# A change to a kernel

A Trainium2 kernel in raw Bass. Each change is traced through the code before it is run; then its result is given, and at the end why.

## The inputs

From the reference program:

~~~python
D_MODEL = 1024
BATCH = 1
SEQ = 256
DEPTH = 2
HEAD_DIM = 64
H_A = 8
KV_RANK = 128
H_IDX = 8
D_IDX = 64
TOPK_MAX = 256
H_B = 8
Q_BLOCK = 128
N_BUCKETS = 32
T5_MAX_DIST = 128
G_C = 8
CHUNK = 128
C_WIDTH = G_C * HEAD_DIM
G_D = 8
D_WIDTH = G_D * HEAD_DIM
CONV_W = 3
D_FF = 2816
N_EVEN = (DEPTH + 1) // 2
N_ODD = DEPTH // 2
ALPHA = (2.0 * DEPTH) ** 0.25
BETA = (8.0 * DEPTH) ** -0.25
LN_EPS = 1e-5
EVEN_WIDTHS = (H_A * HEAD_DIM, KV_RANK, H_IDX * D_IDX, D_IDX, H_IDX,
               H_B * HEAD_DIM, H_B * HEAD_DIM, H_B * HEAD_DIM, H_B)
ODD_WIDTHS = (C_WIDTH, C_WIDTH, D_WIDTH, D_WIDTH, D_WIDTH)
EVEN_PROJ = sum(EVEN_WIDTHS)
ODD_PROJ = sum(ODD_WIDTHS)
EVEN_MIX = H_A * HEAD_DIM + H_B * HEAD_DIM
ODD_MIX = C_WIDTH + D_WIDTH
F32 = jnp.float32
N_MIXERS = 4
GRID_W = 64
MEM_LEN = 256
NORM_EPS = 1e-6
ATT_HEADS = 16
ATT_KV_HEADS = 4
ATT_HEAD_DIM = D_MODEL // ATT_HEADS
ATT_Q_W = ATT_HEADS * ATT_HEAD_DIM
ATT_KV_W = ATT_KV_HEADS * ATT_HEAD_DIM
WINDOW = 128
def setup_inputs(seed=0):
    out = dict(first_inputs(seed))
    for name, value in second_inputs(seed + 1).items():
        if name != "x":
            out[name + "_2"] = value
    return out
def setup_inputs(seed=0):
    import zlib
    import numpy as np
    out = dict(_drawn_inputs(seed))
    spreads = {}
    factors = {'od_sgu_g': 25.086,
     'a_sink_2': 8.0,
     'b_lb_logits_2': 8.0,
     'ffn_conv_b_2': 3.322,
     'od_sgu_b': 2.695}
    for name, (base, spread) in spreads.items():
        noise = np.random.default_rng([zlib.crc32(name.encode()), seed]).standard_normal(out[name].shape)
        drawn = base * np.exp(spread * noise) if base else spread * noise
        out[name] = jnp.asarray(drawn.astype(out[name].dtype))
    for name, factor in factors.items():
        out[name] = (out[name] * factor).astype(out[name].dtype)
    return out
~~~

## The kernel

This version passes the check below. Parts that the changes do not touch are left out, as marked.

~~~python
from contextlib import ExitStack
import numpy as np
import concourse.bass as bass
from concourse import mybir
F32 = mybir.dt.float32
F32R = mybir.dt.float32r
BF16 = mybir.dt.bfloat16
I32 = mybir.dt.int32
ALU = mybir.AluOpType
ACT = mybir.ActivationFunctionType
AX = mybir.AxisListType
ALPHA = 4.0 ** 0.25
# ... lines 13 to 26 left out
        up, down = ("up1", "down1") if kind == 1 else ("up2", "down2")
# ... lines 28 to 69 left out
SCHED, FIRST, FILL = schedule()
# ... lines 71 to 85 left out
LAST = [FIRST["ev_o"] + 3, ffn_down(0, 10), FIRST["od_o"] + 3, ffn_down(1, 10),
# ... lines 87 to 94 left out
NEXT = [l + len(f) + 1 for l, f in zip(LAST, FILL)]
# ... lines 96 to 98 left out
for _name, _w in (("ident", 128), ("cmf", 128), ("tril", 128), ("m64", 256), ("ones", 256), ("m1", 512),
                  ("mbc", 64), ("cos", 256), ("sin", 256), ("rot", 128)):
# ... lines 101 to 112 left out
        self.sem, self.n = sem, 0
    def up(self):
        self.n += 1
        return self.sem
# ... lines 117 to 130 left out
def program(nc, T, out):
    with ExitStack() as ctx:
        pe, ve, ac, po, sp = nc.tensor, nc.vector, nc.scalar, nc.gpsimd, nc.sync
        def sem(name):
            return ctx.enter_context(nc.semaphore("s_" + name))
        def mark(name):
            return Mark(sem(name))
        def sb(name, shape, dt=F32):
            return ctx.enter_context(nc.sbuf_tensor(name, shape, dt))
        raw = [sb(f"raw{i}", [128, 2048]) for i in range(NRAW)]
        whi = [sb(f"whi{i}", [128, 2048], F32R) for i in range(NSPLIT)]
        wlo = [sb(f"wlo{i}", [128, 2048], F32R) for i in range(NSPLIT)]
        XS = sb("XS", [128, 8, 512], F32R)
        MS = sb("MS", [128, 12, 512], F32R)
        xn = sb("xn", [128, 2, 1024])
        yb = sb("yb", [128, 2, 1024])
        gb = sb("gb", [128, 2, 1024])
        cc = sb("cc", [128, NCC])
        pc = sb("pc", [128, NPC])
        cb = sb("cb", [128, 384], BF16)
        st = sb("st", [128, 64])
        nw = sb("nw", [128, 32])
        lb = sb("lb", [128, 48])
        gp = sb("gp", [128, 1024])
        ar = sb("ar", [128, ARENA])
        bank = [ctx.enter_context(nc.psum_tensor(f"ps{i}", [128, 512], F32)) for i in range(8)]
        accs = [[bank[0], bank[1]], [bank[2], bank[3]]]
        skew = nc.dram_tensor("scr_bias", (8, 128 * 384), F32, kind="Internal").ap()
        pre = nc.dram_tensor("scr_pre", (4, 1024), F32, kind="Internal").ap()
        mhalf = st[:, 60:61]
        gb2 = gb[:, :, :].rearrange("p a d -> p (a d)")
        MEM = ar[:, ARENA - 2048:ARENA].rearrange("p (k t) -> p k t", k=8)
        MK = [ar[:, a:a + 1024] for a in (8240, 10306)]
        MV = [ar[:, a + 1024:a + 2048] for a in (8240, 10306)]
        def C(name, rows=128):
            a, b = CC[name]
            return cc[0:rows, a:b]
        def col(name, i=0, rows=128):
            a = PC[name][0] + i
            return pc[0:rows, a:a + 1]
        ident = C("ident")
        identb, cmb, cmb2 = cb[:, 0:128], cb[:, 128:256], cb[:, 256:384]
        d_mem = [sem(f"d_mem{i}") for i in range(2)]
        d_pc, d_id, d_oh, d_cc, d_cb = sem("d_pc"), sem("d_id"), sem("d_oh"), sem("d_cc"), sem("d_cb")
        d_x = [sem(f"d_x{i}") for i in range(2)]
# ... lines 176 to 181 stand in the diff
        dv, aa, pp = mark("dv"), mark("aa"), mark("pp")
        m_sq, m_rw, m_tp, m_ev = mark("m_sq"), mark("m_rw"), mark("m_tp"), mark("m_ev")
        f_out, v_out = mark("f_out"), mark("v_out")
        b_row, b_out = mark("b_row"), mark("b_out")
        x_tp, x_hi, x_lo = mark("x_tp"), mark("x_hi"), mark("x_lo")
        cb_in = mark("cb_in")
        half = mark("half")
        nv, nr, ly, tp = mark("nv"), mark("nr"), mark("ly"), mark("tp")
        xh, xs0, xs1, xr, sq = mark("xh"), mark("xs0"), mark("xs1"), mark("xr"), mark("sq")
        g_tp, g_cp = mark("g_tp"), mark("g_cp")
        ms_hi, ms_lo = mark("ms_hi"), mark("ms_lo")
        a_sc, a_mx, a_ex, a_nm, a_tn, a_va = (mark("a_" + k) for k in ("sc", "mx", "ex", "nm", "tn", "va"))
        a_pt = [mark("a_pt0"), mark("a_pt1")]
        def load(m):
            name, i, w, _ = SCHED[m]
            o = m - NRAW
            if o >= 0:
                if o not in PLACE:
                    sp.wait_ge(w_done, DONE[o])
                else:
                    if POOLT[o]:
                        sp.wait_ge(w_lo_p, LOP[o])
                    if not POOLT[o] or SHARED[o]:
                        sp.wait_ge(w_lo_v, LOV[o])
            if m == 0:
                sp.dma_start(raw[0][:, 0:1024], T[name][i][:, 0:1024]).then_inc(d_w0, 16)
                sp.dma_start(raw[0][:, 1024:2048], T[name][i][:, 1024:2048]).then_inc(w_land[0], 16)
                return
            sp.dma_start(raw[m % NRAW][:, 0:w], T[name][i]).then_inc(w_land[m % NRAW], 16)
        def landed(engine, m):
            engine.wait_ge(w_land[m % NRAW], 16 * (m // NRAW + 1))
        def parts_of(m):
            return whi[PLACE[m] % NSPLIT], wlo[PLACE[m] % NSPLIT]
        def high_part(m):
            if m in PLACE:
                p, w = PLACE[m], SCHED[m][2]
                if m == 0:
                    ac.wait_ge(d_w0, 16)
                    for c in (slice(0, 512), slice(512, 1024)):
                        ac.activation(whi[0][:, c], raw[0][:, c], ACT.Copy).then_inc(w_hi0)
                    landed(ac, 0)
# ... lines 223 to 258 left out
        def dve_weights(m):
            while ahead["dve"] <= min(m, NTILE - 1):
                low_part_dve(ahead["dve"])
                ahead["dve"] += 1
        def sp_weights(m):
            while ahead["sp"] <= min(m, NTILE - 1):
                load(ahead["sp"])
                ahead["sp"] += 1
# ... lines 267 to 275 left out
        def project(m, o, ready=None, blocks=(0, 1)):
            some = blocks[:SCHED[m][2] // 1024]
            hi = high(m)
            for i in some:
                d = o[:, 256 * i:256 * i + 256]
                for k in range(8):
                    if ready and i == 0:
                        ready(k)
                    c = slice(1024 * i + 128 * k, 1024 * i + 128 * k + 128)
                    pe.matmul(d, hi[:, c], XS[:, k, 0:256], start=(k == 0 and i == some[0]), stop=False)
                    pe.matmul(d, hi[:, c], XS[:, k, 256:512], start=False, stop=False)
            lo = low(m)
            for i in some:
                d = o[:, 256 * i:256 * i + 256]
                for k in range(8):
                    c = slice(1024 * i + 128 * k, 1024 * i + 128 * k + 128)
                    last = pe.matmul(d, lo[:, c], XS[:, k, 0:256], start=False, stop=(k == 7 and i == some[-1]))
            if blocks[-1] == 1:
                last.then_inc(w_done)
# ... lines 295 to 308 left out
        def project_first(o):
# ... lines 310 to 322 left out
            project(0, o, blocks=(1,))
# ... lines 324 to 441 left out
        def norm_pe(n):
            if n == 0:
                pe.transpose(bank[7][0:32, 0:128], pc[:, PC["rg"][0]:PC["rg"][1]], ident).then_inc(g_tp.up())
            rows = xn if n < 3 else yb
            for tt in range(2):
                for f, i, j in CUTS[n][tt]:
                    fill_pe(n, f, i, j)
                for q in range(2):
# ... lines 450 to 454 left out
                    for i in range(4):
                        k = 4 * q + i
                        last = pe.transpose(o[:, 128 * i:128 * i + 128], rows[:, tt, 128 * k:128 * k + 128], ident)
# ... lines 458 to 586 left out
        def norm_dve(n):
# ... lines 588 to 590 left out
            elif n == 3:
                layer_norm_dve(n, 0)
                dve_weights(NEXT[n])
# ... lines 594 to 600 left out
            elif n == 6:
# ... lines 602 to 607 left out
                dve_weights(NEXT[n] + 1)
# ... lines 609 to 616 left out
            dve_weights(NEXT[n] + 1)
        def norm_act(n):
# ... lines 619 to 628 left out
            elif n == 6:
# ... lines 630 to 635 left out
                act_weights(NEXT[n] + 1)
# ... lines 637 to 642 left out
            if n < 7:
                xs_act(n, 0)
                if n == 5:
                    act_weights(NEXT[n] + 1)
                xs_act(n, 1)
                fill_act(n)
                act_weights(NEXT[n] + 1)
        def norm_pool(n):
# ... lines 651 to 661 left out
            if n < 7:
                pool_weights(NEXT[n] + 1)
        def gains_sp(n):
# ... lines 665 to 670 left out
            src, rows = (T["c_ln"][n], 2) if n < 4 else (T["c_rg"][n - 4], 1)
            ap = bass.AP(tensor=src.tensor, offset=src.offset, ap=[[0, 128], [1, 1024 * rows]])
            sp.dma_start(gb[:, 0:rows, :].rearrange("p a d -> p (a d)"), ap).then_inc(d_gb, 16)
# ... lines 674 to 686 left out
        r_pt = mark("r_pt")
# ... lines 688 to 734 left out
        def prelude_dve():
# ... lines 736 to 741 left out
            dve_weights(1)
# ... lines 743 to 766 left out
        def prelude_sp():
# ... lines 768 to 770 left out
            sp_weights(1)
# ... lines 772 to 776 left out
            sp_weights(2)
# ... lines 778 to 780 left out
            sp.dma_start(cc[:, 128:], T["c_f32"][:, 128:]).then_inc(d_cc, 16)
            sp_weights(4)
# ... lines 783 to 858 left out
        R = Arena(ar)
# ... lines 860 to 877 left out
        e_ac, e_wi, e_ix, e_re, e_fw = mark("e_ac"), mark("e_wi"), mark("e_ix"), mark("e_re"), mark("e_fw")
        e_fz, e_ab, e_ln, e_cum, e_mb = mark("e_fz"), mark("e_ab"), mark("e_ln"), mark("e_cum"), mark("e_mb")
        e_cn, e_ct, e_qp, e_ql, e_oa, e_po = (mark("e_" + k) for k in ("cn", "ct", "qp", "ql", "oa", "po"))
# ... lines 881 to 891 left out
        def even_pe():
# ... lines 893 to 895 left out
            project(ea + 1, bank[5])
# ... lines 897 to 899 left out
            project(ea + 2, bank[6])
# ... lines 901 to 919 left out
            project(ea + 3, bank[4])
            project(ea + 4, bank[5])
            project(ea + 5, bank[6])
            pe.wait_ge(e_wi.sem, 1)
            project(ea + 6, bank[7])
# ... lines 925 to 929 left out
            project(eb, bank[4])
            pe.wait_ge(e_cum.sem, 8)
            pe.wait_ge(cb_in.sem, 1)
            for i in range(-2, 22):
# ... lines 934 to 950 left out
                if i == 0:
                    pe.wait_ge(e_ac.sem, 12)
                    project(eb + 1, bank[7])
                if i == 3:
                    pe.wait_ge(e_ac.sem, 17)
                    project(ec, bank[7])
# ... lines 957 to 1024 left out
        def even_act():
# ... lines 1026 to 1106 left out
            act_weights(NEXT[0])
        e_sc = mark("e_sc")
        def even_dve():
# ... lines 1110 to 1126 left out
            ve.wait_ge(d_cc, 16)
            ve.wait_ge(e_sc.sem, e_sc.n)
            ve.tensor_tensor(S[:, 0:128], S[:, 0:128], C("cmf"), ALU.add).then_inc(dv.up())
            ve.tensor_tensor(S[:, 256:384], S[:, 256:384], C("cmf"), ALU.add).then_inc(dv.up())
# ... lines 1131 to 1149 left out
            ve.tensor_tensor_scan(FW[z, :], C("ones", 104), FZ[z, :], 0.0, ALU.mult, ALU.add).then_inc(dv.up())
# ... lines 1151 to 1194 left out
            dve_weights(NEXT[0])
        def even_pool():
            pool_weights(NEXT[0])
        def even_sp():
            sp_weights(ea + 6)
# ... lines 1200 to 1205 left out
            sp_weights(eo + 1)
            gains_sp(0)
        R = Arena(ar)
# ... lines 1209 to 1211 left out
        f_cb, f_sm = mark("f_cb"), mark("f_sm")
        f_in, f_ga, f_cv, f_si, f_mu = mark("f_in"), mark("f_ga"), mark("f_cv"), mark("f_si"), mark("f_mu")
# ... lines 1214 to 1271 left out
        def ffn_act(k):
# ... lines 1273 to 1298 left out
            act_weights(NEXT[2 * k + 1])
# ... lines 1300 to 1331 left out
            ve.tensor_tensor(h, h, other, ALU.mult).then_inc(f_mu.up())
        def ffn_dve(k):
            dve_weights(ffn_up(k, 1) + 1)
            for j in range(22):
                t = ffn_up(k, j)
                added_dve(k, j)
                if j:
                    product_dve(k, j - 1)
                taps_dve(k, j)
                if j:
                    ms_low((j - 1) % 8, fH[(j - 1) % 3])
                dve_weights(t + 3)
                if j % 2 and j > 4:
                    dve_weights(t + 4)
            product_dve(k, 21)
            ms_low(21 % 8, fH[21 % 3])
            dve_weights(NEXT[2 * k + 1] - (k == 1))
        def ffn_pool(k):
            pool_weights(NEXT[2 * k + 1])
        def ffn_sp(k):
            sp_weights(ffn_up(k, 10) + 4)
            gains_sp(2 * k + 1)
            if k in (0, 2):
                next_gain_sp(3 if k == 0 else 5)
            sp_weights(NEXT[2 * k + 1])
        R = Arena(ar)
        VG, XC = R(1024), R(1024)
        GN, SW = R(512), R(1024)
        MSR = MS[:, :, :].rearrange("p c t -> p (c t)")
        XH, XL, WH, WL = MSR[:, 4096:5120], MSR[:, 5120:6144], MSR[:, 2048:3072], MSR[:, 3072:4096]
        SB, SP = yb[:, 0, :], yb[:, 1, 0:512].bitcast(BF16)
        SHARE = yb[:, 1, 512:513].bitcast(BF16)[:, 0:1]
        o_sp, o_sb = mark("o_sp"), mark("o_sb")
        o_sw, o_wh, o_wl, o_xh = mark("o_sw"), mark("o_wh"), mark("o_wl"), mark("o_xh")
        S1, S2, S3 = R(16), R(16), R(16)
        U = R(1024)
        GC = [R(256) for _ in range(2)]
        ZB = [R(260) for _ in range(4)]
        OY = [R(256) for _ in range(4)]
        OX = [R(256) for _ in range(2)]
        o_vg, o_u, o_sq, o_gc, o_z, o_vn = (mark("o_" + k) for k in ("vg", "u", "sq", "gc", "z", "vn"))
# ... lines 1373 to 1378 stand in the diff
            project(ot, bank[4])
            project(ot + 1, bank[5])
            filled(1)
            project(ot + 2, bank[6])
            project(ot + 3, bank[7])
            pe.wait_ge(o_u.sem, 1)
            project(ot + 4, bank[4])
            pe.wait_ge(o_u.sem, 2)
            project(ot + 5, bank[5])
            pe.wait_ge(o_wl.sem, 2)
            pe.wait_ge(o_sp.sem, 5)
            for c in range(4):
                o = bank[[6, 7, 4, 5][c]]
                pe.wait_ge(o_z.sem, c + 1)
                pe.matmul(o[:, :].rearrange("p (t n) -> p t n", t=2), SHARE.to_broadcast([128, 128]),
                          SP[:, 256 * c:256 * c + 256].unsqueeze(1).to_broadcast([128, 2, 256]), start=True, stop=False)
                w = slice(256 * c, 256 * c + 256)
                for tt in range(2):
                    d = o[:, 256 * tt:256 * tt + 256]
                    x = slice(512 * tt + 128 * c, 512 * tt + 128 * c + 128)
                    pe.matmul(d, XH[:, x], WH[:, w], start=False, stop=False)
                    pe.matmul(d, XL[:, x], WH[:, w], start=False, stop=False)
                    last = pe.matmul(d, XH[:, x], WL[:, w], start=False, stop=(tt == 1))
                last.then_inc(o_mx.up())
            for j in range(2):
                pe.wait_ge(o_x.sem, j + 1)
                project(ot + 6 + j, bank[6 + j])
            output(oo, 8, ms_ready(M0))
        def odd_act():
            act_weights(ov + 3)
            for tt in range(2):
                ac.wait_ge(w_done, DONE[ov + 1] - 1 + tt)
                ac.activation(VG[:, 512 * tt:512 * tt + 512], bank[tt][:, :], ACT.Gelu_apprx_tanh).then_inc(o_vg.up())
            for j in range(2):
                act_weights(ot + j + 2)
                ac.wait_ge(w_done, DONE[ot + j])
                ac.activation(U[:, 512 * j:512 * j + 512], bank[4 + j][:, :], ACT.Gelu_apprx_tanh).then_inc(o_u.up())
            ac.wait_ge(o_sq.sem, 1)
            ac.activation(XC, VG, ACT.Square).then_inc(o_sx.up())
            ac.wait_ge(o_sw.sem, 1)
            ac.activation(WH, SW, ACT.Copy).then_inc(o_wh.up())
            for i in range(4):
                act_weights(ot + i + 4)
                if i == 1:
                    ac.wait_ge(o_vn.sem, 1)
                    ac.activation(XH, XC, ACT.Copy).then_inc(o_xh.up())
                ac.wait_ge(w_done, DONE[ot + 2 + i])
                if i >= 2:
                    ac.wait_ge(o_z.sem, i - 1)
                ac.activation(GC[i % 2], bank[[6, 7, 4, 5][i]][:, 0:256], ACT.Copy).then_inc(o_gc.up())
            act_weights(oo)
            for c in range(4):
                ac.wait_ge(o_x.sem, c + 1)
                ms_high(c, OX[c % 2])
            for j in range(2):
                act_weights(ot + 6 + j + 2)
                for i in range(2):
                    c = 2 * j + i
                    ac.wait_ge(o_x.sem, 4 + c + 1)
                    ms_high(4 + c, OX[c % 2])
            act_weights(NEXT[2])
        def odd_dve():
            ve.wait_ge(d_sw, 16)
            ve.tensor_tensor(SW.rearrange("p (g t) -> p g t", g=8), SW.rearrange("p (g t) -> p g t", g=8),
                             C("tril").unsqueeze(1).to_broadcast([128, 8, 128]), ALU.mult).then_inc(o_sw.up())
# ... lines 1444 to 1449 stand in the diff
            ve.wait_ge(o_sp.sem, 4)
            ve.wait_ge(o_sb.sem, 1)
            ve.tensor_tensor(SB[96:128], SB[96:128], SP[96:128], ALU.subtract).then_inc(o_sb.up())
            v3 = VG.rearrange("p (g d) -> p g d", d=64)
            x3 = XC.rearrange("p (g d) -> p g d", d=64)
            ve.wait_ge(o_vg.sem, 2)
            ve.tensor_reduce(S1, v3, AX.X, ALU.add).then_inc(dv.up())
            ve.wait_ge(dv.sem, dv.n)
            ve.tensor_scalar(S1, S1, 1.0 / 64, None, ALU.mult).then_inc(dv.up())
            ve.wait_ge(dv.sem, dv.n)
            ve.tensor_tensor(v3, v3, S1.unsqueeze(2).to_broadcast([128, 16, 64]), ALU.subtract).then_inc(o_sq.up())
            dve_weights(ot + 3)
            ve.wait_ge(o_sx.sem, 1)
            ve.tensor_reduce(S2, x3, AX.X, ALU.add).then_inc(dv.up())
            ve.wait_ge(dv.sem, dv.n)
            newton(S3, S2, 1.0 / 64, LN_EPS)
            ve.tensor_tensor(x3, v3, S3.unsqueeze(2).to_broadcast([128, 16, 64]), ALU.mult).then_inc(dv.up())
            ve.wait_ge(dv.sem, dv.n)
            ve.wait_ge(d_gn, 16)
            ve.tensor_tensor(XC.rearrange("p (t d) -> p t d", t=2), XC.rearrange("p (t d) -> p t d", t=2),
                             GN.unsqueeze(1).to_broadcast([128, 2, 512]), ALU.mult).then_inc(o_vn.up())
            dve_weights(ot + 4)
            ve.wait_ge(o_wh.sem, 1)
            ve.tensor_tensor(WL, SW, WH.bitcast(F32), ALU.subtract).then_inc(o_wl.up())
            for i in range(4):
                if i < 3:
                    dve_weights(ot + 5 + i)
                if i == 1:
                    ve.wait_ge(o_xh.sem, 1)
                    ve.tensor_tensor(XL, XC, XH.bitcast(F32), ALU.subtract).then_inc(o_wl.up())
                zb, y, o = ZB[i], OY[i], bank[[6, 7, 4, 5][i]]
                w = [col("oc", 3 * i + k) for k in range(3)]
                ve.wait_ge(o_gc.sem, i + 1)
                ve.tensor_tensor(zb[:, 2:258], GC[i % 2], o[:, 256:512], ALU.mult).then_inc(o_z.up())
                ve.wait_ge(o_z.sem, i + 1)
                ve.tensor_scalar(y, zb[:, 2:258], w[2], None, ALU.mult).then_inc(dv.up())
                ve.wait_ge(dv.sem, dv.n)
                ve.scalar_tensor_tensor(y, zb[:, 1:257], w[1], y, ALU.mult, ALU.add).then_inc(dv.up())
                ve.wait_ge(dv.sem, dv.n)
                ve.scalar_tensor_tensor(y, zb[:, 0:256], w[0], y, ALU.mult, ALU.add).then_inc(dv.up())
            for c in range(4):
                if c == 2:
                    dve_weights(oo)
# ... lines 1493 to 1509 left out
            dve_weights(NEXT[2])
        def odd_pool():
# ... lines 1512 to 1522 left out
            pool_weights(NEXT[2])
        def odd_sp():
# ... lines 1525 to 1527 left out
            sp_weights(ov + 2)
            sp.wait_ge(xr.sem, xr_at(1, 1, 1))
            sp.dma_start(SB, bass.AP(tensor=T["od_sgu_b"].tensor, offset=0, ap=[[0, 128], [1, 1024]])).then_inc(d_sb, 16)
            sp_weights(oo + 1)
            gains_sp(2)
        class Cross:
            def __init__(self, m0, layer, base, ms1, pbank, vbank, s, t, P, PT, NM):
                a = (10818, 12354)[layer]
                self.MK, self.MV, self.XQ = MK[layer], MV[layer], ar[:, a:a + 1024]
                self.m0, self.layer, self.base, self.ms1 = m0, layer, base, ms1
                self.pbank, self.vbank, self.s, self.t = pbank, vbank, s, t
                self.P, self.PT, self.NM = P, PT, NM
                self.xq, self.va = mark(f"c_xq{layer}"), mark(f"c_va{layer}")
        csegs = [(0, 256), (256, 512)]
        cpairs = [(0, 0), (128, 256), (256, 128), (384, 384)]
        def cross_score(X, o, h):
            pe.wait_ge(X.xq.sem, h // 2 + 1)
            for tt in range(2):
                c = 256 * h + 128 * tt
                last = pe.matmul(o[:, 256 * tt:256 * tt + 256], X.XQ[:, c:c + 128], X.MK[:, 256 * h:256 * h + 256],
                                 start=True, stop=True)
            return last
        def cross_value(X, h, at):
            n = len(X.vbank)
            if X.layer == 0 and h in (0, 3):
                pe.wait_ge(ms_lo.sem, X.ms1 + h // 3)
            if X.layer == 1 and h >= 2:
                pe.wait_ge(ms_lo.sem, X.ms1 + h - 1)
            for s in range(2):
                last = pe.matmul(X.vbank[h % n][:, 0:256], X.MV[:, 512 * s + 128 * h:512 * s + 128 * h + 128],
                                 X.PT[at % 2][:, 256 * s:256 * s + 256], start=(s == 0), stop=(s == 1))
            last.then_inc(a_va.up())
        def cross_query_act(X, j):
            ac.wait_ge(w_done, DONE[X.m0 + j])
            ac.activation(X.XQ[:, 512 * j:512 * j + 512], X.pbank[j][:, :], ACT.Copy,
                          scale=float(np.float32(128 ** -0.5))).then_inc(X.xq.up())
        R = Arena(ar)
        KR, QR, VN = R(512), R(2048), R(512)
        wQ = [R(512) for _ in range(2)]
        wT = [R(512) for _ in range(2)]
        wP = [R(512) for _ in range(4)]
        wPT = [R(512) for _ in range(2)]
        wNM = [R(8) for _ in range(4)]
        NS = R(16)
        wS, wTB, wV = [bank[4], bank[5]], [bank[6], bank[6]], [bank[7][:, 0:256], bank[7][:, 256:512]]
        wIN = [bank[1], bank[0], bank[1], bank[0], bank[1]]
        wk, wv, wq, wp, wx, wo = (FIRST["wa_" + k] for k in "kvqpxo")
        wX = [wV[0], bank[4], bank[5], wV[1]]
        X0 = Cross(wx, 0, 16 + 16, MS0["window"] + 8, [bank[0], bank[3]], wX, wS, wTB, wP, wPT, wNM)
        QS = MS[:, 0:8, :].rearrange("p c (r t) -> p c r t", r=2)
# ... lines 1578 to 1625 stand in the diff
                    output_low(wo + k // 2, k % 2, k)
                if 0 <= i - 3 < 20:
                    if i > 3:
                        turned_pe(i - 4, WB)
                    pe.wait_ge(a_na.sem, i - 2)
                    turn_pe(i - 3, WB, wTB, wP, cpairs)
                if 0 <= i - 4 < 16 and i % 2:
                    turned_pe(i - 5, WB)
                    turned_pe(i - 4, WB)
                    window_values(i - 5)
                if 16 <= i - 4 < 20:
                    turned_pe(i - 4, WB)
                    cross_value(X0, i - 20, i - 4)
            accumulate([wo + 4, wo + 5], MS, [8, 9, 10, 11], 1024, accs, ms_ready(W0), False, True)
        wOUT = [9, 10, 12, 14, 16, 18, 20, 22]
        wREST = [9, 11, 13, 15, 17, 19, 21, 23]
        def output_high(m, j, k, base):
            hi = high(m)
            pe.wait_ge(ms_lo.sem, base + k + 1)
            for tt in range(2):
                for p in range(2):
                    x = MS[:, k, 256 * p + 128 * tt:256 * p + 128 * tt + 128]
                    for h in range(2):
                        pe.matmul(accs[tt][h][:, 0:512], x, hi[:, 1024 * j + 512 * h:1024 * j + 512 * h + 512],
                                  start=(k == 0 and p == 0), stop=False)
        def output_low(m, j, k):
            lo = low(m)
            for tt in range(2):
                sh = MS[:, k, 128 * tt:128 * tt + 128]
                for h in range(2):
                    last = pe.matmul(accs[tt][h][:, 0:512], sh, lo[:, 1024 * j + 512 * h:1024 * j + 512 * h + 512],
                                     start=False, stop=False)
            if j == 1:
                last.then_inc(w_done)
        def window_score(o, i):
            c, r, h = whead(i)
            pe.wait_ge(r_qs.sem, 2 + c // 2)
            for tt in range(2):
                t = slice(128 * tt, 128 * tt + 128)
                pe.matmul(o[:, 256 * tt:256 * tt + 256], QS[:, c, r, t], KD[:, c // 4, r, :], start=(tt == 0), stop=False)
                pe.matmul(o[:, 256 * tt:256 * tt + 256], QS[:, c, r, t], KL[:, c // 4, r, :], start=False, stop=False)
            for tt in range(2):
                d = o[:, 128:256] if tt == 0 else o[:, 256:384]
                last = pe.matmul(d, identb, cmb if tt == 0 else cmb2, start=False, stop=(tt == 1))
            return last
        def window_values(i):
            c = i // 2
            o = wV[c % 2]
            if c >= 1:
                pe.wait_ge(ms_lo.sem, W0 + c)
            for s in range(2):
                for r in range(2):
                    kvh = 2 * (c // 4) + r
                    last = pe.matmul(o[64 * r:64 * r + 64, 0:256], VN[:, 256 * s + 64 * kvh:256 * s + 64 * kvh + 64],
                                     wPT[r][:, 256 * s:256 * s + 256], start=(s == 0), stop=(s == 1))
                    if s == 1:
                        last.then_inc(a_va.up())
        def sink_of(i):
            if i >= 16:
                return None
            h = whead(i)[2]
            return col("sink", h), NS[:, h:h + 1]
        def rope_in_act(i):
            ac.wait_ge(w_done, DONE[[wk, wq, wp, wp + 1, wp + 2][i]])
            if i >= 2:
                ac.wait_ge(r_out.sem, i - 1)
            ac.activation(wQ[i % 2], wIN[i][:, :], ACT.Copy, scale=0.125 if i else 1.0).then_inc(r_in.up())
        def rope_dve(i):
            v2 = lambda ap: ap.rearrange("p (a n) -> p a n", a=2)
# ... lines 1695 to 1703 stand in the diff
            return slice(64 * r, 64 * r + 64)
        def split_act(i):
            ac.wait_ge(r_out.sem, i + 1)
            for r in range(2):
                if i == 0:
                    src = KR[head_rows(r), :].rearrange("p (j t) -> p j t", j=2)
                    ac.activation(KD[head_rows(1 - r), :, r, :], src, ACT.Copy)
                    ins = ac.activation(KD[head_rows(r), :, r, :], src, ACT.Copy)
                else:
                    src = QR[head_rows(r), 512 * i - 512:512 * i].rearrange("p (c t) -> p c t", c=2)
                    ins = ac.activation(QS[head_rows(r), 2 * i - 2:2 * i, r, :], src, ACT.Copy)
            ins.then_inc(r_qh.up())
        def split_dve(i):
            ve.wait_ge(r_qh.sem, i + 1)
            for r in range(2):
                if i == 0:
                    src = KR[head_rows(r), :].rearrange("p (j t) -> p j t", j=2)
                    ve.memset(KL[head_rows(1 - r), :, r, :].bitcast(F32), 0.0)
                    ins = ve.tensor_tensor(KL[head_rows(r), :, r, :], src, KD[head_rows(r), :, r, :].bitcast(F32), ALU.subtract)
                else:
                    src = QR[head_rows(r), 512 * i - 512:512 * i].rearrange("p (c t) -> p c t", c=2)
                    ins = ve.tensor_tensor(QS[head_rows(1 - r), 2 * i - 2:2 * i, r, :], src,
                                           QS[head_rows(r), 2 * i - 2:2 * i, r, :].bitcast(F32), ALU.subtract)
            ins.then_inc(r_qs.up())
# ... lines 1728 to 1734 stand in the diff
            act_weights(wp)
            rope_in_act(1)
# ... lines 1737 to 1751 stand in the diff
                    pair_act((i - 4) // 2, W0, wV, WB + i - 3)
# ... lines 1753 to 1766 stand in the diff
                    act_weights(wHIGH[i])
            act_weights(NEXT[4])
# ... lines 1769 to 1782 stand in the diff
                if i == 20:
                    root_of_sum_dve(19, WB, wP, wNM, sink_of(19))
                if 0 <= i < 20:
                    top_dve(i, WB, wS, wNM, csegs, sink_of(i))
                if 0 <= i - 3 < 20:
                    copy_dve(i - 3, WB, wTB, wPT, 512)
                if 0 <= i - 4 < 16 and i % 2:
                    p = (i - 4) // 2
# ... lines 1791 to 1806 stand in the diff
        R = Arena(ar)
        HV = yb
        SZ, SQ = R(512), R(512)
        SN = [R(512) for _ in range(2)]
        LF = R(514)
        QQ = [R(256) for _ in range(2)]
        GT = [R(256) for _ in range(2)]
        FL, FE = R(512), R(512)
        X1_, X2_, X3_ = R(256), R(512), R(512)
        HS = [R(512) for _ in range(2)]
        UD = R(64)
        SR, RS = R(256), R(256)
        UG = [R(256) for _ in range(2)]
        ON = [R(256) for _ in range(2)]
        AA, EG, MM = R(48), R(48), R(16)
        M32, M8, EPS = R(256), R(16), R(1)
        hPT = [R(512) for _ in range(2)]
        hNM = [R(8) for _ in range(4)]
        assert R.at <= 10306
        hP = [gb2[:, 512 * i:512 * i + 512] for i in range(4)]
        DD, PP, NN, CS = hP
        lf = LF.rearrange("p (d t) -> p d t", d=2)
        BZ, BQ = [bank[0], bank[1]], [bank[2], bank[3]]
        MAIN, DIAG, HVAL, HSUM = bank[4], bank[5], bank[6], bank[7]
        hv, hx, hw, ht, ho = (FIRST["hg_" + k] for k in "vxwto")
        HB, H0 = 36, MS0["hgrn"]
        xS, xT = [bank[6], bank[7]], [bank[4], bank[5]]
        X1 = Cross(hx, 1, 36, H0, xT, xT, xS, xT, hP, hPT, hNM)
        l_e, l_x = mark("l_e"), mark("l_x")
        h_vn, h_sz, h_sq, h_gt, h_lf = (mark("h_" + k) for k in ("vn", "sz", "sq", "gt", "lf"))
        h_di, h_de, h_fa, h_sc, h_mk = (mark("h_" + k) for k in ("di", "de", "fa", "sc", "mk"))
        h_va, h_sr, h_su, h_rs, h_ug, h_on = (mark("h_" + k) for k in ("va", "sr", "su", "rs", "ug", "on"))
        lo0 = PC["lbl"][0]
        l0, l1 = pc[:, lo0:lo0 + 16], pc[:, lo0 + 16:lo0 + 32]
        lm, e0, e1 = lb[:, 0:16], lb[:, 16:32], lb[:, 32:48]
        def at_z(h):
            return ht + 2 * h
        def at_q(h):
            return ht + 2 * h + 1
        def hgrn_pe():
            accumulate([hv], XS, [0, 1], 1024, accs, xs_half(6 - 1), True, False, halves=True)
            filled(5)
            project(hx, bank[4], xs_both(6 - 1))
            project(hx + 1, bank[5])
# ... lines 1851 to 1863 left out
            for n in range(10):
                if n < 8:
# ... lines 1866 to 1869 left out
                    project(at_z(n), BZ[n % 2])
# ... lines 1871 to 1880 left out
                if n < 8:
# ... lines 1882 to 1885 left out
                    project(at_q(n), BQ[n % 2])
# ... lines 1887 to 1940 left out
        def squares_pe(h):
# ... lines 1942 to 1944 left out
            pe.matmul(HSUM[:, 0:256], C("ones")[:, 0:128], SR, start=True, stop=True).then_inc(h_su.up())
        def hgrn_act():
# ... lines 1947 to 1950 left out
            cross_query_act(X1, 0)
            act_weights(hw + 1)
            cross_query_act(X1, 1)
# ... lines 1954 to 2019 left out
            act_weights(NEXT[6])
# ... lines 2021 to 2032 left out
        def hgrn_dve():
# ... lines 2034 to 2058 left out
            dve_weights(hw + 1)
            top_dve(0, HB, xS, hNM, csegs)
            top_dve(1, HB, xS, hNM, csegs)
            dve_weights(hw + 2)
# ... lines 2063 to 2067 left out
            dve_weights(at_z(0))
# ... lines 2069 to 2072 left out
            dve_weights(at_z(1))
            copy_dve(3, HB, xT, hPT, 512)
            dve_weights(at_q(1))
            cross_split_dve(2)
            cross_split_dve(3)
            for n in range(1, 11):
# ... lines 2079 to 2084 left out
                dve_weights(min(at_z(n + 1), LAST[6]))
# ... lines 2086 to 2100 left out
                dve_weights(min(at_q(n + 1), LAST[6]))
            dve_weights(NEXT[6])
# ... lines 2103 to 2130 left out
        def masked_dve(h):
# ... lines 2132 to 2135 left out
            ve.tensor_tensor(s, MAIN[:, :], C("m1"), ALU.mult).then_inc(dv.up())
            ve.tensor_tensor(UD, DIAG[:, 0:64], C("mbc"), ALU.mult).then_inc(h_mk.up())
# ... lines 2138 to 2168 left out
        def hgrn_pool():
# ... lines 2170 to 2177 left out
            pool_weights(NEXT[6])
        def hgrn_sp():
            sp_weights(LAST[6])
# ... lines 2181 to 2274 left out
def constants():
# ... lines 2276 to 2300 left out
    put("sin", np.tile(np.sin(ang), (4, 1)))
    rot = np.zeros((128, 128))
    for b in (0, 64):
        for i in range(32):
            rot[b + i + 32, b + i] = -1.0
            rot[b + i, b + i + 32] = 1.0
    put("rot", rot)
# ... lines 2308 to 2316 left out
def layouts(d):
# ... lines 2318 to 2322 left out
    def rows(w):
# ... lines 2324 to 2331 left out
    r["mem_v"] = np.concatenate([rows(mk[l][:, 512:]) for l in range(2)])
# ... lines 2333 to 2336 left out
    wx = np.concatenate([w, fw], axis=1)
# ... lines 2338 to 2340 left out
    r["ev_a"] = tiles(wx, span(2768) + [kd] + qi + ck + [qb[0], kb[0], qb[1], kb[1], qb[2], kb[2], qb[3]])
    r["ev_a"] = r["ev_a"][:7]
    ev_b = tiles(wx, [kb[3], qa[0], qa[1], qa[2]])
    r["ev_b"] = ev_b
    r["ev_c"] = tiles(wx, [qa[3], qa[3]])[:, :, 0:1024].copy()
    r["ev_v"] = rows(w[:, 2248:2760])
    r["ev_o"] = rows(a["ev_w_o"][0])
    r["w_uk"] = np.ascontiguousarray(a["ev_w_uk"][0].reshape(4, 2, 128, 64).transpose(1, 3, 0, 2)).reshape(128, 512)
    r["w_uv"] = np.ascontiguousarray(a["ev_w_uv"][0].transpose(1, 0, 2)).reshape(128, 512)
    for name, src, dn in (("1", "ffn_w_up", "ffn_w_down"), ("2", "ffn_w_in_2", "ffn_w_out_2")):
        r["up" + name] = np.concatenate([
            tiles(a[src][l], [c for j in range(22) for c in (span(128 * j)[0], span(2816 + 128 * j)[0])]) for l in range(2)])
        r["down" + name] = np.concatenate([rows(a[dn][l]) for l in range(2)])
    w = a["od_w_in"][0]
    u, gb_, gc, z = span(0, 4), span(1024, 4), span(1536, 4), span(2048, 4)
    r["od_v"] = rows(w[:, 512:1024])
    r["od_t"] = tiles(w, u + [c for i in range(4) for c in (gc[i], z[i])] + gb_)
    r["od_o"] = rows(a["od_w_o"][0])
# ... lines 2359 to 2364 left out
    r["wa_v"] = rows(w[:, 1280:1536])
# ... lines 2366 to 2368 left out
    r["wa_o"] = rows(a["a_w_out_2"][0][order])
    w = a["b_w_in_2"][0]
    r["hg_v"] = rows(w[:, 1024:2048])
# ... lines 2372 to 2374 left out
    r["hg_o"] = rows(a["b_w_out_2"][0])
# ... lines 2376 to 2402 left out
def kernel(**inputs):
# ... lines 2404 to 2407 left out
    T = {k: nc.dram_tensor(f"in_{k}", v.shape, mybir.dt.from_np(v.dtype), kind="ExternalInput").ap() for k, v in r.items()}
# ... lines 2409 to 2412 left out
~~~

## The check

Each version is built for the chip and then run in the instruction-level simulator with its race detector on. The run must end, and the outputs must be finite and agree with the reference within bounds. A version can fail by a data race, a semaphore race, a deadlock, NaN or inf, wrong values, a read of memory that it has not written, or a refusal by the build. The simulator fills memory that was never written with NaN and refuses most reads of bytes that still belong to an earlier tile.

## Change 1, to the kernel above

~~~diff
--- before.py
+++ after.py
@@ -176,6 +176,7 @@
         d_skw, d_bh, d_wk, d_wv = sem("d_skw"), sem("d_bh"), sem("d_wk"), sem("d_wv")
         d_gb, d_pre, d_gp, d_gn, d_sw, d_sb = sem("d_gb"), sem("d_pre"), sem("d_gp"), sem("d_gn"), sem("d_sw"), sem("d_sb")
         d_out = sem("d_out")
+        d_rot = sem("d_rot")
         w_land = [sem(f"w_land{r}") for r in range(NRAW)]
         d_w0, w_hi0, w_lo0 = sem("d_w0"), sem("w_hi0"), sem("w_lo0")
         w_hi, w_lo_p, w_lo_v, w_done = sem("w_hi"), sem("w_lo_p"), sem("w_lo_v"), sem("w_done")
@@ -1373,6 +1374,7 @@
         o_mx, o_x, o_sx = mark("o_mx"), mark("o_x"), mark("o_sx")
         ov, ot, oo = FIRST["od_v"], FIRST["od_t"], FIRST["od_o"]
         M0 = MS0["odd"]
+        r_sg = mark("r_sg")
         def odd_pe():
             accumulate([ov], XS, [0, 1, 2, 3], 512, [[bank[0]], [bank[1]]], xs_half(1), True, False, halves=True)
             accumulate([ov + 1], XS, [4, 5, 6, 7], 512, [[bank[0]], [bank[1]]], xs_half(1), False, True, halves=True)
@@ -1444,6 +1446,10 @@
             for zb in ZB:
                 ins = ve.memset(zb[:, 0:2], 0.0)
             ins.then_inc(dv.up())
+            ve.wait_ge(d_cc, 16)
+            for q in (0, 2):
+                rows = C("sin")[32 * q:32 * q + 32, :]
+                ve.tensor_scalar(rows, rows, -1.0, None, ALU.mult).then_inc(r_sg.up())
             dve_weights(ot)
             ve.wait_ge(o_sp.sem, 3)
             ve.tensor_tensor(SB[64:128], SB[64:128], SP[64:128], ALU.subtract).then_inc(o_sb.up())
@@ -1578,48 +1584,46 @@
         KD = MS[:, 8:10, :].rearrange("p c (r t) -> p c r t", r=2)
         KL = MS[:, 10:12, :].rearrange("p c (r t) -> p c r t", r=2)
         r_qh, r_qs = mark("r_qh"), mark("r_qs")
-        r_ns, r_in, r_rot, r_out, r_vn = mark("r_ns"), mark("r_in"), mark("r_rot"), mark("r_out"), mark("r_vn")
+        r_ns, r_in, r_out, r_vn = mark("r_ns"), mark("r_in"), mark("r_out"), mark("r_vn")
         WB, W0 = 16, MS0["window"]
         a_rc, a_na = mark("a_rc"), mark("a_na")
         def whead(i):
             c, r = i // 2, i % 2
             return c, r, (c % 4) + 4 * r + 8 * (c // 4)
-        def rotate_pe(i):
-            pe.wait_ge(r_in.sem, i + 1)
-            if i:
-                pe.wait_ge(r_out.sem, i)
-            pe.matmul(bank[2][:, :], C("rot"), wQ[i % 2], start=True, stop=True).then_inc(r_rot.up())
+        def rotate_sp(i):
+            sp.wait_ge(r_in.sem, i + 1)
+            for q in range(4):
+                a, b = 32 * q, 32 * (q ^ 1)
+                sp.dma_start(wT[i % 2][a:a + 32, :], wQ[i % 2][b:b + 32, :]).then_inc(d_rot, 16)
         def window_pe():
             project(wk, wIN[0], xs_both(3))
             filled(3)
             project(wq, wIN[1])
-            rotate_pe(0)
             accumulate([wv], XS, list(range(8)), 256, [[bank[3][:, 0:256]], [bank[3][:, 256:512]]], no_wait, True, True)
-            rotate_pe(1)
-            project(wp, wIN[2])
+            project(wp, wIN[2], blocks=(0,))
             for i in range(-2, 26):
                 if 0 <= i < 20:
                     if i == 0:
                         pe.wait_ge(r_vn.sem, 2)
                     top_pe(i, WB, wS, lambda o, i=i: window_score(o, i) if i < 16 else cross_score(X0, o, i - 16))
-                if i in (0, 1):
+                if i == 0:
+                    project(wp, wIN[2], blocks=(1,))
+                if i in (1, 2):
                     pe.wait_ge(r_in.sem, 2)
-                    project(wp + 1, wIN[3], blocks=(i,))
-                if i in (2, 3):
+                    project(wp + 1, wIN[3], blocks=(i - 1,))
+                if i in (3, 4):
                     pe.wait_ge(r_in.sem, 3)
-                    project(wp + 2, wIN[4], blocks=(i - 2,))
-                if i in (4, 5):
+                    project(wp + 2, wIN[4], blocks=(i - 3,))
+                if i in (5, 6):
                     pe.wait_ge(r_in.sem, 4)
-                    project(wx, bank[0], blocks=(i - 4,))
-                if i in (6, 8):
-                    project(wx + 1, bank[3], blocks=(i // 2 - 3,))
-                if i in (0, 3, 5):
-                    rotate_pe({0: 2, 3: 3, 5: 4}[i])
+                    project(wx, bank[0], blocks=(i - 5,))
+                if i in (7, 8):
+                    project(wx + 1, bank[3], blocks=(i - 7,))
                 if i in wOUT:
                     k = wOUT.index(i)
                     if k == 0:
                         pe.wait_ge(X0.xq.sem, 2)
-                        pe.wait_ge(r_out.sem, 5)
+                        pe.wait_ge(r_in.sem, 5)
                     output_high(wo + k // 2, k % 2, k, W0)
                 if i in wREST:
                     k = wREST.index(i)
@@ -1695,9 +1699,12 @@
             bc = lambda name: C(name).unsqueeze(1).to_broadcast([128, 2, 256])
             dst = KR if i == 0 else QR[:, 512 * i - 512:512 * i]
             q, x = wQ[i % 2], wT[i % 2]
-            ve.wait_ge(r_rot.sem, i + 1)
-            ve.tensor_tensor(v2(x), v2(bank[2][:, :]), bc("sin"), ALU.mult).then_inc(dv.up())
+            if i == 0:
+                ve.wait_ge(r_sg.sem, 2)
+            ve.wait_ge(r_in.sem, i + 1)
             ve.tensor_tensor(v2(dst), v2(q), bc("cos"), ALU.mult).then_inc(dv.up())
+            ve.wait_ge(d_rot, 64 * (i + 1))
+            ve.tensor_tensor(v2(x), v2(x), bc("sin"), ALU.mult).then_inc(dv.up())
             ve.wait_ge(dv.sem, dv.n)
             ve.tensor_tensor(dst, dst, x, ALU.add).then_inc(r_out.up())
         def head_rows(r):
@@ -1728,7 +1735,9 @@
         def pair_act(p, ms0, V, ready):
             ac.wait_ge(a_va.sem, ready)
             ms_high(p, V[p % 2][:, 0:256])
-        wHIGH = {0: wx, 3: wx + 1, 6: wo, 8: wo + 1, 10: wo + 2, 11: wo + 3, 15: wo + 4, 19: wo + 5, 23: NEXT[4]}
+        wHIGH = {2: wx, 4: wx + 1, 6: wo, 8: wo + 1, 10: wo + 2, 11: wo + 3, 15: wo + 4, 19: wo + 5, 23: NEXT[4]}
+        wROPE = {1: 2, 4: 3, 7: 4}
+        wSPLIT = {2: 2, 6: 3, 8: 4}
         def window_act():
             act_weights(wv)
             rope_in_act(0)
@@ -1737,15 +1746,12 @@
             ac.wait_ge(r_ns.sem, 1)
             split_act(0)
             act_weights(wp + 1)
+            split_act(1)
             for tt in range(2):
                 ac.wait_ge(w_done, DONE[wv])
                 ac.activation(VN[:, 256 * tt:256 * tt + 256], bank[3][:, 256 * tt:256 * tt + 256], ACT.Copy).then_inc(r_vn.up())
-            split_act(1)
             act_weights(wp + 2)
-            rope_in_act(2)
             for i in range(-2, 26):
-                if i in (2, 4, 6):
-                    split_act(1 + i // 2)
                 if 0 <= i - 3 < 20:
                     copy_act(i - 3, WB, wTB, wPT, 512)
                 if 0 <= i - 4 < 16 and i % 2:
@@ -1753,14 +1759,16 @@
                 if 16 <= i - 4 < 20:
                     ac.wait_ge(a_va.sem, WB + i - 3)
                     ms_high(8 + i - 20, wX[i - 20][:, 0:256])
-                if i in (2, 4):
-                    rope_in_act(2 + i // 2)
-                if i in (6, 8):
-                    cross_query_act(X0, i // 2 - 3)
+                if i in (1, 3, 5):
+                    rope_in_act((i + 3) // 2)
+                if i in (7, 8):
+                    cross_query_act(X0, i - 7)
                 if 0 <= i - 2 < 19:
                     first_half_act(i - 2, wP, wNM)
                 if i == 20:
                     first_half_act(19, wP, wNM)
+                if i in wSPLIT:
+                    split_act(wSPLIT[i])
                 if 0 <= i < 20:
                     soft_act(i, WB, wS, wP, wNM, csegs, sink_of(i))
                 if i in wHIGH:
@@ -1769,14 +1777,12 @@
         def window_dve():
             a, b = PC["sink"]
             ve.tensor_scalar(NS, pc[:, a:b], -1.0, None, ALU.mult).then_inc(r_ns.up())
-            dve_weights(wv)
+            dve_weights(wp)
             rope_dve(0)
-            dve_weights(wp)
+            rope_dve(1)
             split_dve(0)
-            rope_dve(1)
+            split_dve(1)
             dve_weights(wp + 1)
-            split_dve(1)
-            dve_weights(wp + 2)
             for i in range(-2, 26):
                 if 0 <= i - 2 < 19:
                     root_of_sum_dve(i - 2, WB, wP, wNM, sink_of(i - 2))
@@ -1791,16 +1797,26 @@
                     ms_low(p, wV[p % 2][:, 0:256])
                 if 16 <= i - 4 < 20:
                     ms_low(8 + i - 20, wX[i - 20][:, 0:256])
-                if i in (1, 3):
-                    dve_weights(wx + i // 2)
+                if i in wROPE:
+                    rope_dve(wROPE[i])
+                if i in wSPLIT:
+                    split_dve(wSPLIT[i])
                 if i in (0, 3, 5):
-                    rope_dve({0: 2, 3: 3, 5: 4}[i])
-                if i in (2, 4, 6):
-                    split_dve(1 + i // 2)
+                    dve_weights({0: wp + 2, 3: wx, 5: wx + 1}[i])
             dve_weights(NEXT[4])
         def window_pool():
             pool_weights(NEXT[4])
         def window_sp():
+            sp_weights(wp + 1)
+            rotate_sp(0)
+            sp_weights(wp + 2)
+            rotate_sp(1)
+            sp_weights(wx + 1)
+            rotate_sp(2)
+            sp_weights(wo)
+            rotate_sp(3)
+            sp_weights(wo + 1)
+            rotate_sp(4)
             sp_weights(wo + 3)
             gains_sp(4)
             next_gain_sp(4)
~~~

### Trace

1. The diff, in order.
- New DMA semaphore `d_rot`; new mark `r_sg`.
- `odd_dve`: waits `d_cc`, then negates `C("sin")` in rows 0–31 and 64–95 in place.
- `rotate_pe` (a matmul into bank[2], waits `r_in` and `r_out`) goes. `rotate_sp(i)` issues four SBUF-to-SBUF DMAs from `wQ[i % 2]` to `wT[i % 2]`, each adding 16 to `d_rot`.
- `window_pe`: `wp`, `wp + 1`, `wp + 2`, `wx`, `wx + 1` are projected at later trips; the first `output_high` waits `r_in` 5 instead of `r_out` 5.
- `rope_dve`: waits `r_sg` once, then `r_in`, then `d_rot` at `64 * (i + 1)`; multiplies `wT` by sin in place.
- `wHIGH` changes; `wROPE` and `wSPLIT` are new; ACT and DVE calls move.
- `window_sp`: weight loads alternate with `rotate_sp(0)` to `rotate_sp(4)`.

2. Are the values of the rotation kept? The constants give `rot[b + i + 32, b + i] = -1.0` and `rot[b + i, b + i + 32] = 1.0`, so row b+i receives minus row b+i+32, and row b+i+32 receives plus row b+i. The DMA uses `a, b = 32 * q, 32 * (q ^ 1)`: 0 from 32, 32 from 0, 64 from 96, 96 from 64. The minus belongs to rows 0–31 and 64–95, exactly q in `(0, 2)`. The values agree. `r_sg` counts 2, and `ve.wait_ge(r_sg.sem, 2)` covers both writes. The printed code reads sin only in the rope.

3. Are the DMAs legal? Each moves `[32, 512]` fp32 between two SBUF tiles, partitions in dim 0, element size unchanged, issued from SP. Nothing in that shape is refused by the Trainium skill's DMA page. The DVE multiplies take both inputs on all 128 rows, so their start quadrants match.

4. Which waits went with `rotate_pe`? On PE, `r_in >= 1` and `r_in >= 2` stood before `project(wp, wIN[2])`, which writes bank[1]. `rope_in_act(0)` reads bank[1]. Can the matmuls of `wp` now overtake that read? `project` calls `high(m)`, whose body is left out, but it is the place where PE gets ACT's high part. ACT's order is `act_weights(wv)`, `rope_in_act(0)`, `act_weights(wp)`, so the high part of `wp` follows the bank[1] read on ACT, a strict FIFO queue. That stands, provided `high` waits for it.

5. The other banks: `wp + 1` into bank[0] waits `r_in` 2; `wp + 2` into bank[1] waits `r_in` 3; `wx` into bank[0] waits `r_in` 4; `wx + 1` into bank[3] follows `r_vn` 2 at i = 0. `output_high` opens banks 0–3 after `X0.xq` 2 and `r_in` 5. Bank[2] no longer has a rope reader. These close.

6. Are splits ready for the scores? `window_score` waits `2 + c // 2`: i = 0 needs splits 0 and 1 (before the loop), i = 4 needs split 2 (trip 2), i = 8 split 3 (trip 6), i = 12 split 4 (trip 8). `rope_in_act(2)` at ACT trip 1 needs `wp` complete, which PE issues at trip 0. `rope_dve(2)`, `(3)`, `(4)` at DVE trips 1, 4, 7 precede their splits. No cycle appears among PE, ACT and DVE.

7. Can SP block the rope? With `wx` as `wp + 3` and `wo` as `wp + 5` (the schedule itself is left out), `load(wp + 2)` before `rotate_sp(1)` needs tile `wp + 2 - NRAW`. DVE has gone through `dve_weights(wp)` before `rope_dve(0)`. So NRAW of at least 2 suffices; the later groups (`wx + 1`, `wo`, `wo + 1`) give the same bound. NRAW of 1 would hang, and its value is not printed.

8. Now the completion count. `rope_dve(0)` waits `d_rot` 64, meaning all of group 0; `rope_dve(1)` waits 128. May group 1 be in flight while DVE still waits for 64? SP issues group 0, does `sp_weights(wp + 2)`, then waits `r_in` 2 and issues group 1. `r_in` 2 comes from `rope_in_act(1)`, whose `if i >= 2:` skips the `r_out` wait. On ACT, `split_act(0)`, the first `r_out` wait printed, comes after `rope_in_act(1)`.

9. Does the load between them order it? By step 7 it waits for splits of tile `wp` or earlier, and `dve_weights(wp)` stands before `rope_dve(0)`. So it does not depend on the 64 having been met. SP waits on neither `d_rot` nor `r_out` between the two groups.

10. Eight DMAs, 128 increments in total, can therefore be outstanding together. The Trainium skill's DMA page warns of exactly this: with two DMAs in flight on one semaphore, the later one's early engine completions fill the earlier one's count, and same-queue issue does not order completion. On HWDGE, each `[32, 512]` copy may also spread over several engines that finish independently. So 64 can be met by, say, 48 from group 0 and 16 from group 1, while a quarter of `wT[0]` is stale. Different increments can meet the wait.

11. Consequences: `rope_dve(0)` may read `wT[0]` early, and `rope_in_act(2)`, which trusts `r_out` 1, may overwrite `wQ[0]` under a live DMA. Both follow from the same unsound wait.

12. Later groups. Group 2 needs `r_in` 3 at ACT trip 1, after `split_act(1)` waited `r_out` 2: ordered after `rope_dve(1)`. Group 3 at ACT trip 3 follows `split_act(2)`, which waits `r_out` 3: ordered. Group 4 comes from `rope_in_act(4)` at trip 5, with `r_out >= 3` only; `split_act(3)`, which waits `r_out` 4, is at trip 6. DVE runs `top_dve(4)` before `rope_dve(3)`, so the printed ACT work does not clearly follow its wait for 256. A second exposure is possible there.

13. Weighing: values, operands and banks hold on the printed lines, and a hang needs NRAW of 1. The shared `d_rot`, with groups 0 and 1 unordered against the wait for 64, exists structurally whatever the timing. The race detector should report that wait first; a data race on `wT[0]` or `wQ[0]` is its secondary form. The forecast is a semaphore race on `d_rot`.

Verdict before the run: it fails with a semaphore race (chance of passing: 17 in 100).

### Result

The version failed with a semaphore race.

~~~text
SemaphoreRace: DVE (I-12971) waits for semaphore $120 s_d_rot >= 64, which can be met by SP (I-15128) (incremented it to 16), SP (I-15129) (incremented it to 32), SP (I-15130) (incremented it to 48), SP (I-15131) (incremented it to 64) and also by SP (I-15129) (incremented it to 32), SP (I-15130) (incremented it to 48), SP (I-15131) (incremented it to 64), SP (I-15135) (incremented it to 80): on hardware the wait may pass after either.
~~~

## Trying a fix

Steps 8 to 10 found it: DVE's wait is s_d_rot >= 64; SP I-15128 to I-15131 are rotate_sp(0), and I-15135, counted to 80, opens rotate_sp(1). A repair can order each group after the preceding wait; r_out supplies that, for step 12's group 4 too.

~~~diff
--- before.py
+++ after.py
@@ -1593,4 +1593,6 @@
         def rotate_sp(i):
             sp.wait_ge(r_in.sem, i + 1)
+            if i:
+                sp.wait_ge(r_out.sem, i)
             for q in range(4):
                 a, b = 32 * q, 32 * (q ^ 1)
~~~

r_out i is raised by the add behind rope_dve(i - 1)'s wait for 64 * i, so every increment of group i follows that wait, groups 1 and 4 included. No semaphore is added. SP now blocks on DVE, but the loads that those ropes need stand earlier on SP, so no cycle shows on the printed lines. The remaining risk is a data race or stall in left-out lines that the first report hid. Chance of passing: 84 in 100.

The patched version passed the check.

The pass confirms that ordering each group behind the previous rope removes the fault; it was not run on a chip. The patch cures it with more order than two buffers need: group 1's DMAs no longer overlap `rope_dve(0)`, and SP's loads after `rotate_sp(1)` queue behind that rope. Groups 2 and 3 already had this order through `split_act`, so the wait adds it for groups 1 and 4. Group 4's need was not tested alone.

## Why change 1 failed

The rule comes from the message and from the Trainium skill's DMA page: a completion wait is sound if no later DMA on the same semaphore can supply part of its count.

Before the change, `rotate_pe` carried `if i:` and `pe.wait_ge(r_out.sem, i)`, there for the reuse of bank[2]. `rotate_sp` kept the `r_in` wait and dropped that one.

A chip could be harmed too: the page describes early increments of a later DMA filling the count while data is stale. `wT[0]` could lack 32 rows (not run).

The trace in hindsight. The forecast was right, by the reported cause. Steps 8 to 10 decided it.

Step 1 is false where "`wx + 1` are projected at later trips": block 1 of `wx + 1` stays at trip 8, and block 0 of `wp` stays before the loop.

Step 11 is false where `rope_in_act(2)` "may overwrite `wQ[0]` under a live DMA", and step 13 repeats it with its data race on `wQ[0]`. On ACT, `split_act(1)` stands before `rope_in_act(2)` and waits for `r_out` 2, which `rope_dve(1)` raises after its wait for 128. Group 2 cannot have been issued by then, because it needs `r_in` 3, so only groups 0 and 1 can supply the 128 and all eight copies have landed. The early read of `wT[0]` stands.

Steps 7 and 9 rest on the unseen `NRAW` and schedule, and step 4 on the unseen `high`. The pass of the patched version, which keeps those lines, settles the hang and bank doubts for the simulator.

The exposure of group 4 in step 12 is not named by the message. The patched version closes it: `rotate_sp(4)` waits for `r_out` 4, which `rope_dve(3)` raises after its wait for 256.

To carry over. When groups of DMAs count on one semaphore, check that the next group's increments are ordered after the consumer's wait for the previous group, or after all the increments which that wait counts. With two buffers, trace the producer's gate for trips 0 and 1, where the reuse wait is skipped.
